# A change to a kernel

A Trainium2 kernel in raw Bass. Each change is traced through the code before it is run; then its result is given, and at the end why.

## The inputs

From the reference program:

~~~python
D_MODEL = 1024
BATCH = 1
SEQ = 256
DEPTH = 2
CHUNK = 64
N_META = 16
Q_BLOCK = 128
EPS = 1e-5
N_A_LAYERS = DEPTH // 2
N_B_LAYERS = DEPTH - N_A_LAYERS
DIFF_HEAD_DIM = 64
DIFF_HEADS = D_MODEL // (2 * DIFF_HEAD_DIM)
DIFF_V_DIM = 2 * DIFF_HEAD_DIM
ROPE_THETA = 500000.0
ROT_DIM = DIFF_HEAD_DIM // 4
MLA_HEADS = D_MODEL // 64
MLA_NOPE = 64
MLA_ROPE = 32
MLA_V = 64
Q_LORA = 3 * D_MODEL // 8
KV_LORA = D_MODEL // 4
MLA_ROPE_THETA = 10000.0
D_FF = 128 * ((8 * D_MODEL // 3 + 127) // 128)
CONV_W = 3
HEAD_DIM = 64
N_HEADS_A = D_MODEL // (2 * HEAD_DIM)
N_HEADS_B = D_MODEL // (2 * HEAD_DIM)
N_KV_B = N_HEADS_B // 4
N_HEADS_C = D_MODEL // HEAD_DIM
WINDOW_B = 128
DILATION_PAIRS = ((128, 1), (512, 4), (2048, 16))
BLOCK = 128
D_FF_2 = 4 * D_MODEL
EPS_2 = 1e-6
EVEN_IN_WIDTH = 3 * N_HEADS_A * HEAD_DIM + N_HEADS_B * HEAD_DIM + 2 * N_KV_B * HEAD_DIM
EVEN_MIX_WIDTH = (N_HEADS_A + N_HEADS_B) * HEAD_DIM
ODD_MIX_WIDTH = N_HEADS_C * HEAD_DIM
def setup_inputs(seed=0):
    out = dict(first_inputs(seed))
    for name, value in second_inputs(seed + 1).items():
        if name != "x":
            out[name + "_2"] = value
    return out
def setup_inputs(seed=0):
    import zlib
    import numpy as np
    out = dict(_drawn_inputs(seed))
    spreads = {}
    factors = {'a_sub_norm': 2.834,
     'kv_norm': 8.0,
     'kv_a_norm': 8.0,
     'b_attn_norm': 8.0,
     'b_q_a_norm': 8.0,
     'ffn_norm': 2.823,
     'ffn_conv_b': 8.0,
     'g_mix_2': 4.286,
     'a_q_gain_2': 8.0,
     'a_k_gain_2': 8.0,
     'b_q_gain_2': 8.0,
     'b_k_gain_2': 8.0,
     'c_q_gain_2': 8.0,
     'c_k_gain_2': 8.0,
     'b_sinks_2': 24.304}
    for name, (base, spread) in spreads.items():
        noise = np.random.default_rng([zlib.crc32(name.encode()), seed]).standard_normal(out[name].shape)
        drawn = base * np.exp(spread * noise) if base else spread * noise
        out[name] = __import__('jax').numpy.asarray(drawn.astype(out[name].dtype))
    for name, factor in factors.items():
        out[name] = (out[name] * factor).astype(out[name].dtype)
    return out
~~~

## The kernel

This version passes the check below. Parts that the changes do not touch are left out, as marked.

~~~python
from contextlib import ExitStack
import numpy as np
import concourse.bass as bass
from concourse import mybir
F32 = mybir.dt.float32
F32R = mybir.dt.float32r
ALU = mybir.AluOpType
ACT = mybir.ActivationFunctionType
AX = mybir.AxisListType
ds = bass.ds
P = 128
D = 1024
META = 16
SEQ = 256
T = META + SEQ
KC = D // P
# ... lines 17 to 23 left out
BANK = 512
# ... lines 25 to 27 left out
NEG = -1e30
X2_AT = 19200
BIG = 3e38
def columns(*parts):
    at, where = 0, {}
# ... lines 33 to 36 left out
VEC, NVEC = columns(("kv", 8), ("b_attn", 8), ("ffn0", 8), ("ffn1", 8), ("final", 8),
# ... lines 38 to 40 left out
CST, NCST = columns(("ident", P), ("cosA", T), ("sinA", T), ("upper", P), ("heads", P), ("cosR", T),
# ... lines 42 to 102 left out
B_TURNED = 2 + BANK
# ... lines 104 to 109 left out
    before = None
# ... lines 111 to 114 left out
        st.slot0, st.turn, st.before = len(sizes), turn, before
# ... lines 116 to 158 left out
def program(nc, tokens, weights, vecs, consts, even_bias, forget_w, out):
    ST, SIZES = stages()
    NSLOTS = len(SIZES)
    with ExitStack() as ctx:
# ... lines 163 to 176 left out
        cst = sb("cst", NCST)
# ... lines 178 to 188 left out
        sq = sb("sq", T)
# ... lines 190 to 202 left out
        oA = overlay("A_", ("qk", 16 * T, F32), ("vT", 2 * T, F32), ("V", 2 * D, F32), ("Vm", D, F32), ("S", 4 * 416, F32),
                     ("PT", 2 * A_TURNED, F32), ("tmp", 4 * T, F32), ("shuf", 2 * T, F32), ("rot", 2 * T, F32),
                     ("cosr", T, F32), ("sinr", T, F32), ("sq", KC * T, F32), ("nsq", 2 * T, F32), ("ln", T, F32),
                     ("rcol", 4, F32), ("c2", 16, F32), ("mS", 256, F32), ("mP", 256, F32), ("PTq", 256, F32),
                     ("am", 64, F32))
        oA["y"], oA["rs"] = oA["sq"][:, 0:2 * T], oA["sq"][:, 2 * T:4 * T]
# ... lines 209 to 220 stand in the diff
                ("nln", 2 * SEQ, F32), ("nrs", 2 * SEQ, F32), ("rcol", 2, F32))
        oE = overlay("E_", ("qk", 13 * SEQ, F32), ("V", 2 * 640, F32), *PAIR, ("bias", 16 * 384, F32), ("es", 16, F32), ("vT", SEQ, F32))
        oO = overlay("O_", ("qk", 16 * SEQ, F32), ("V", 2 * D, F32), *PAIR, ("cs", SEQ, F32), ("z", 32, F32), ("az", 32, F32), ("lf", 2 * P, F32),
# ... lines 224 to 226 left out
        def bank(b, lo=0, n=BANK, parts=slice(0, P)):
            return ps[parts, b * BANK + lo:b * BANK + lo + n]
        def c_(name, lo=0, n=None, parts=slice(0, P)):
            at = CST[name] + lo
            return cst[parts, at:at + n]
# ... lines 232 to 251 left out
        b_gaps_clear, b_tails_clear, b_meta_placed = sem("b_gaps_clear"), sem("b_tails_clear"), sem("b_meta_placed")
# ... lines 253 to 256 left out
        f_summed, f_scaled, f_lned, f_exped, f_made = (sem(n) for n in ("f_summed", "f_scaled", "f_lned", "f_exped", "f_made"))
# ... lines 258 to 267 left out
        meta_scored, meta_exped, meta_dve = sem("meta_scored"), sem("meta_exped"), sem("meta_dve")
# ... lines 269 to 402 left out
        N, X = {}, {}
# ... lines 404 to 507 left out
        def from_raw(name):
            p = X[name]
# ... lines 510 to 534 left out
        def c_tile(m):
            return oB["c_hi"][:, m * T:m * T + T], oB["c_lo"][:, m * T:m * T + T]
        def b_at(n, e, t):
            return (n % 2 * 2 + e) * 416 + 144 * t
        def c_gain(m):
            return v_("kv_a", m) if m < 2 else v_("q_a", m - 2)
# ... lines 541 to 546 stand in the diff
            return atB.scored + (n - 4) // 2 * 2 + 2
        def a_block(kind, u):
            return [s for s, q in enumerate(ST["a_in"].seq) if q[2] == 8 * kind + u][0]
# ... lines 550 to 565 left out
        def _(sp):
            def load(st, i, j):
# ... lines 568 to 590 left out
                if isinstance(i, int) and s == 1:
# ... lines 592 to 595 left out
                    sp.dma_start(cst[:, 0:FIRST], consts[:, 0:FIRST]).then_inc(consts_first, 16)
                    return
                sp.dma_start(raw[:, at:at + n], row).then_inc(landed[s % RAW], 16)
                if isinstance(i, int) and s == 2:
                    sp.dma_start(cst[:, FIRST:NCST], consts[:, FIRST:NCST]).then_inc(consts_in, 16)
# ... lines 601 to 614 left out
        def _(pe):
# ... lines 616 to 622 left out
            def slot(st, i, j, first):
# ... lines 624 to 637 left out
                for c, b in order:
# ... lines 639 to 668 left out
                    mm = passes(target, s, slice(w0, w0 + st.mw), xs, kc == 0, kc == st.spg * st.kcs - 1)
# ... lines 670 to 685 left out
            def mixed_part(st, s, c):
# ... lines 687 to 709 left out
                if kind == "qk":
                    mm = passes(bank(bank_of(st, s), 0, st.n), at, slice(w0, w1), x, c == 0, c == KC - 1)
                else:
# ... lines 713 to 716 left out
                    mm = pe.matmul(to, x[1], w_hi[:, at + w0:at + w1], start=False, stop=c == KC - 1)
                if c == KC - 1:
                    mm.then_inc(done, 1)
# ... lines 720 to 745 left out
            def latent_block(st, s, cs=None):
# ... lines 747 to 750 left out
                mm, last_half = None, None
                for c in range(kcs) if cs is None else cs:
# ... lines 753 to 778 left out
                    if kind != "v":
                        mm = passes(to, slot_at, slice(w0, w0 + width), x, c == 0, c == kcs - 1)
                        continue
                    rows = slice(0, P if m < 4 else META)
                    x = [v[:, m // 2 * P:m // 2 * P + rows.stop] for v in x]
                    to = bank(bank_of(st, s), 0, 512, rows)
                    pe.matmul(to, x[0], w_parts[0], start=c == 0, stop=False)
                    pe.matmul(to, x[0], w_parts[1], start=False, stop=False)
                    mm = pe.matmul(to, x[1], w_parts[0], start=False, stop=c == kcs - 1)
                if cs is None or kcs - 1 in cs:
                    mm.then_inc(done, 1)
            def latent_sum(b, blocks):
                pe.wait_ge(lat_added, 1 if blocks[0] == 0 else 3)
                lo = latent_first("c", blocks[0])
                for m in blocks:
                    mm = pe.matmul(bank(b, lo, T - lo), ones[:, :], oB["sq"][:, m * T + lo:m * T + T], start=m == blocks[0], stop=m == blocks[-1])
                mm.then_inc(f_summed, 1)
            def turn_factors():
                pe.wait_ge(f_made, 4)
                ident = cst[0:16, CST["ident"]:CST["ident"] + 16]
                for i, (f, lo) in enumerate(((oB["fk"], 0), (oB["fq"], META))):
# ... lines 800 to 806 stand in the diff
                pe.wait_ge(freedA, freed_a(a.st, latent("n", max(n, 1))))
                pe.wait_ge(q_copied, n + 1)
                if n == 0:
                    pe.wait_ge(kr_clear, 2)
                    pe.wait_ge(kr_placed, 32)
                if n == 1:
                    pe.wait_ge(freedA, freed_a(a.st, latent("v", 4)))
# ... lines 814 to 823 stand in the diff
                    for t, (col, nk) in enumerate(((0, 144), (144, T))):
                        mm = pe.matmul(bank(score_bank(n, e), col, nk), stacked("Q", n, e, META + t * P, P), stacked("K", n, e, 0, nk),
                                       start=True, stop=True)
                mm.then_inc(scored, 1)
            def latent_turn(a, n):
# ... lines 829 to 833 left out
                for e in range(2):
                    for to, at in ((192, b_at(n, e, 0) + P), (384, b_at(n, e, 1) + 2 * P)):
                        pe.transpose(bank(5 + e, to, P, slice(0, META)), oB["S"][:, at:at + META], c_("ident", 0, P))
                for e in range(2):
                    q0, q1 = b_at(n, e, 0), b_at(n, e, 1)
                    for to, at in ((0, q0), (128, q1), (320, q1 + P)):
                        tr = pe.transpose(bank(5 + e, to, P), oB["S"][:, at:at + P], c_("ident", 0, P))
                tr.then_inc(turned, 1)
            def latent_mix(a, n):
# ... lines 843 to 845 left out
                pe.wait_ge(b_meta_placed, n // 2 + 1)
# ... lines 847 to 849 left out
                for k, (v, keys, lo, cols, to) in enumerate((("V", P, 0, 258, 0), ("V", P, 258, 192, 66), ("Vm", 80, 450, 64, 194))):
                    for e in range(2):
                        at, f = (n % 2 * 2 + e) * B_TURNED + lo, k % 2 * D + vc + 64 * e
                        mm = pe.matmul(bank(7, to, cols, slice(64 * e, 64 * e + 64)), oB[v][0:keys, f:f + 64],
                                       oB["PT"][0:keys, at:at + cols], start=k == 0, stop=k == 2)
                mm.then_inc(mixed, 1)
# ... lines 856 to 877 left out
            def out_head(st, a, steps):
                pieces = [(b, c) for b in range(4) for c in range(4)] + [(b, c) for c in range(4, 8) for b in range(4)]
                for i, (b, c) in enumerate(pieces):
                    mm = out_part(st, a, b, c)
                    if a.name == "A" and (b, c) == (3, 3):
                        mm.then_inc(slot0_read, 1)
                    if i in PLACES[a.name]:
                        steps(PLACES[a.name].index(i))
                for half in range(2):
                    for b in range(4, 8):
                        for c in range(4 * half, 4 * half + 4):
                            mm = out_part(st, a, b, c)
                    if half == 0:
                        mm.then_inc(slot_read, 1)
            def out_part(st, a, k, c):
# ... lines 893 to 897 left out
                if c == 0:
# ... lines 899 to 901 left out
                    elif k < 4:
                        pe.wait_ge(maxed, a.maxed + 4 * PAIRS)
                        if a.name == "B":
                            pe.wait_ge(meta_scored, PAIRS // 2)
# ... lines 906 to 911 left out
                mm = passes(bank(bank_of(st, k), 0, st.n), s, slice(w0, w0 + P), operand(c, st.n), c == 0, c == KC - 1)
                if c == KC - 1:
                    mm.then_inc(done, 1)
# ... lines 915 to 922 left out
            def turn_rstd(a):
# ... lines 924 to 927 left out
                for t in range(2):
                    tr = pe.transpose(bank(2, t * P, P), over_t[:, t * P:t * P + P], c_("ident", 0, P))
# ... lines 930 to 943 left out
            def turn_bv(a):
                pe.wait_ge(freedD, freed_d(a.st, 5))
                pe.wait_ge(n_ln, a.head + 4)
                for t in range(2):
                    tr = pe.transpose(bank(2, t * P, P), a.o["vT"][:, t * P:t * P + P], c_("ident", 0, P))
                tr.then_inc(bv_turned, 1)
            def pair_scores(a, n):
# ... lines 951 to 961 left out
                for t, (col, nk) in enumerate(((0, P), (P, SEQ))):
                    for e in range(2):
                        p = slice(64 * e, 64 * e + 64)
                        mm = pe.matmul(bank(3 + e, col, nk), a.o["qk"][p, q + t * P:q + t * P + P], a.o["qk"][p, k:k + nk],
                                       start=a.name == "E", stop=a.name == "E" or t == 1)
                mm.then_inc(scored, 1)
            def pair_turn(a, n):
# ... lines 969 to 974 left out
                for e in range(2):
                    at = (n % 2 * 2 + e) * 384
                    for b in range(3):
                        tr = pe.transpose(bank(5 + e, b * P, P), a.o["S"][:, at + b * P:at + b * P + P], c_("ident", 0, P))
                    tr.then_inc(turned, 1)
            def pair_mix(a, n):
# ... lines 981 to 988 left out
                for k, (lo, cols) in enumerate(((0, SEQ), (P, P))):
                    for e in range(2):
                        at, vc = (n % 2 * 2 + e) * 384 + k * SEQ, k * a.vwidth + v_at(a, n, e)
                        mm = pe.matmul(bank(7, n % 2 * SEQ + lo, cols, slice(64 * e, 64 * e + 64)), a.o["V"][:, vc:vc + 64],
# ... lines 993 to 1157 left out
        def _(act):
# ... lines 1159 to 1169 left out
            def first_square(c):
                act.activation(oA["sq"][:, c * T:c * T + T], hcol(c, 0, T), ACT.Square).then_inc(first_sq, 1)
# ... lines 1172 to 1220 left out
            def gated_tap(st, i, j):
# ... lines 1222 to 1225 left out
                act.activation(oF["conv"][:, cv:cv + n], oF["abuf"][:, ab:ab + n], ACT.Identity,
                               scale=vec[:, ds(i * 4 + at, 1)], bias=vec[:, ds(i * 4 + bias, 1)]).then_inc(tapped, 1)
# ... lines 1228 to 1305 left out
            def latent_stage(st, a, x):
                for s in range(1, a.end + 1):
# ... lines 1308 to 1317 left out
                    if s == 10:
                        act.wait_ge(f_turned, 1)
                        for to, i, by in ((oB["rk"], 0, 1.0), (oB["rq"], 1, -(96 ** -0.5))):
                            act.activation(to[:, 0:3].unsqueeze(2), bank(6, 48 * i, 48).rearrange("p (t c) -> p t c", t=3)[:, :, 0:1],
                                           ACT.Copy, scale=by).then_inc(f_stored, 1)
                    if s <= a.last and st.seq[s][1] in "nrv" and s not in st.d_blocks:
                        latent_store(st, s)
                    for g in range(PAIRS // 2):
                        if s == COPY_AT[g]:
                            for n in (2 * g, 2 * g + 1):
                                act.wait_ge(q_roped, n + 2)
                                act.activation(stacked("Q", n, 1, META - 2, SEQ + 2, slice(64, P)),
                                               stacked("Q", n, 0, META - 2, SEQ + 2, slice(64, P)), ACT.Copy).then_inc(q_copied, 1)
# ... lines 1331 to 1351 left out
            def latent_split(st, s):
# ... lines 1353 to 1355 left out
                act.activation(oB["sq"][:, s * T + lo:s * T + T], src_ps, ACT.Square).then_inc(sq_made, 1)
                act.activation(c_tile(s)[0][:, lo:T], src_ps, ACT.Copy, scale=c_gain(s)).then_inc(latent_hi, 1)
            def factor(q):
                act.wait_ge(f_scaled, q + 1)
                lo = latent_first("c", 2 * q)
                act.activation(ln_v[:, lo:T], xn[:, 2 * T + lo:3 * T], ACT.Ln, scale=1.0 / (384 if q else 256), bias=eps[:, 0:1]).then_inc(f_lned, 1)
                act.wait_ge(f_lned, q + 1)
                to = oB["fq" if q else "fk"]
                act.activation(to[:, lo:T], ln_v[:, lo:T], ACT.Exp, scale=-0.5).then_inc(f_exped, 1)
            def latent_store(st, s):
# ... lines 1366 to 1368 left out
                if kind == "n":
# ... lines 1370 to 1372 left out
                    for e in range(2):
                        op = act.activation(stacked("Q", m, e, lo, T - lo, slice(0, 64)), bank(b, lo, T - lo, slice(64 * e, 64 * e + 64)), ACT.Copy)
# ... lines 1375 to 1380 left out
                if kind == "v":
                    act.wait_ge(f_stored, 1)
                    t, at = m // 2, m % 2 * 512
                    if t < 2:
                        act.activation(oB["V"][:, t * D + at:t * D + at + 512], bank(b), ACT.Copy, scale=oB["rk"][:, t:t + 1])\
                           .then_inc(freedA, 1)
                    else:
                        act.wait_ge(vm_clear, 1)
                        act.activation(oB["Vm"][0:META, at:at + 512], bank(b, 0, 512, slice(0, META)), ACT.Copy,
                                       scale=oB["rk"][0:META, 2:3]).then_inc(freedA, 1)
            def latent_pt(a, n):
# ... lines 1392 to 1394 left out
                for e in range(2):
                    at = (n % 2 * 2 + e) * B_TURNED + 2
                    op = act.activation(oB["PT"][:, at:at + BANK], bank(5 + e), ACT.Copy)
                op.then_inc(pt_out, 1)
            def latent_probs(a, n):
# ... lines 1400 to 1402 left out
                for e in range(2):
                    for t, (col, nk) in enumerate(((0, 144), (144, T))):
                        at, k = b_at(n, e, t), 4 * n + 2 * t + e
                        view = oB["S"][:, at:at + nk]
                        act.activation(view, view, ACT.Exp, scale=oB["rq"][:, t:t + 1], bias=oB["nb"][:, k:k + 1],
# ... lines 1408 to 1417 stand in the diff
                    if half == 0:
                        act.wait_ge(landed[slot_at % RAW], 16 * (slot_at // RAW + 1))
                    part(slot_at, half)
            def second_rstd():
                n = N["mix0"]
                act.wait_ge(second, 2)
                act.activation(ln_v[:, 0:SEQ], xn[:, 0:SEQ], ACT.Ln, scale=1.0 / D, bias=eps[:, 1:2]).then_inc(lned, 1)
                act.wait_ge(lned, n.lned + 1)
                act.activation(rstd2[:, :], ln_v[:, 0:SEQ], ACT.Exp, scale=-0.5).then_inc(rstd_made, 1)
# ... lines 1427 to 1430 left out
            def forget_step(s):
                if s == 4:
                    act.wait_ge(gate_d, 4)
                    act.activation(oO["az"][:, :], oO["az"][:, :], ACT.Exp, scale=-1.0).then_inc(gate_a, 1)
                    act.wait_ge(gate_a, 3)
                    act.activation(oO["az"][:, :], oO["az"][:, :], ACT.Ln, bias=1.0).then_inc(gate_a, 1)
                if s == 6:
                    act.wait_ge(summed_up, 1)
                    act.activation(oO["c2"][:, P:P + SEQ], bank(7, 0, SEQ), ACT.Copy, scale=-8.0)
                    act.activation(oO["c2"][:, 0:P], bank(7, 0, P), ACT.Copy, scale=-8.0).then_inc(gate_a, 1)
            def turned_rstd(a):
                act.wait_ge(rcol_turned, a.rcol_turned + 1)
                act.activation(a.o["rcol"][:, 0:2].unsqueeze(2),
# ... lines 1444 to 1452 left out
            def head_rstd(a, u):
# ... lines 1454 to 1457 left out
                act.activation(a.o["nln"][:, b:b + SEQ], bank(head_bank(u), 0, SEQ), ACT.Ln, scale=1.0 / 64,
                               bias=eps[:, 1:2]).then_inc(n_ln, 1)
# ... lines 1460 to 1462 left out
                act.activation(a.o["nrs"][:, b:b + SEQ], a.o["nln"][:, b:b + SEQ], ACT.Exp, scale=-0.5).then_inc(n_rs, 1)
            def pair_v(a, s):
# ... lines 1465 to 1468 left out
                act.activation(a.o["V"][:, t * a.vwidth + lo:t * a.vwidth + lo + w], bank(bank_of(a.st, s), 0, w), ACT.Copy,
                               scale=a.o["rcol"][:, t:t + 1]).then_inc(freedA, 1)
            def pair_pt(a, n):
# ... lines 1472 to 1475 left out
                act.activation(a.o["PT"][:, at:at + 384], bank(6, 0, 384), ACT.Copy).then_inc(pt2_out, 1)
            def pair_probs(a, n):
                for e in range(2):
                    for t, (col, nk) in enumerate(((0, P), (P, SEQ))):
# ... lines 1480 to 1482 left out
                        act.activation(view, view, ACT.Exp, scale=-1.0, bias=nmax[:, k:k + 1],
                                       accum_out=den[:, k:k + 1]).then_inc(exped, 1)
                if a.name == "E" and n < 4:
                    act.wait_ge(sunk, n + 1)
                    es = oE["es"][:, 4 * n:4 * n + 4]
                    act.activation(es, es, ACT.Exp).then_inc(es_made, 1)
# ... lines 1489 to 1491 left out
            def norm_rstd(n):
                act.wait_ge(summed, n.summed + 1)
                act.activation(ln_v[:, 0:n.n], bank(4, 0, n.n), ACT.Ln, scale=1.0 / n.dim,
                               bias=eps[:, n.eps:n.eps + 1]).then_inc(lned, 1)
                act.wait_ge(lned, n.lned + 1)
                act.activation(n.over[:, 0:n.n], ln_v[:, 0:n.n], ACT.Exp, scale=-0.5).then_inc(rstd_made, 1)
            def heads_stage(st, a, x):
                for s in range(a.end + 1):
# ... lines 1500 to 1515 left out
                    for u in pair_at(TURN_AT, a, s):
# ... lines 1517 to 1520 left out
                        act.activation(oA["PT"][:, at:at + BANK], bank(5), ACT.Copy).then_inc(pt_out, 1)
# ... lines 1522 to 1555 left out
            def values_out(a, u):
# ... lines 1557 to 1561 left out
                for t in range(2):
                    op = act.activation(oA["V"][:, t * D + u * P:t * D + u * P + P], bank(2, t * P, P), ACT.Copy,
                                        scale=oA["rcol"][:, t:t + 1])
                op.then_inc(v_out, 1)
            def sub_rstd(a, u):
                act.wait_ge(a_summed, u + 1)
                act.activation(oA["ln"][:, :], bank(2, 0, T), ACT.Ln, scale=1.0 / P, bias=eps[:, 0:1]).then_inc(a_lned, 1)
# ... lines 1569 to 1571 left out
                act.activation(oA["rs"][:, u % 2 * T:u % 2 * T + T], oA["ln"][:, :], ACT.Exp, scale=-0.5).then_inc(a_rsed, 1)
            def first_probs(a, u):
                for m in range(2):
                    for t, nk in enumerate((144, T)):
# ... lines 1576 to 1578 left out
                        act.activation(view, view, ACT.Exp, scale=-1.0, bias=nmax[:, k:k + 1],
                                       accum_out=den[:, k:k + 1]).then_inc(exped, 1)
                act.wait_ge(a_meta_shifted, u + 1)
                view = oA["mS"][0:META, 32 * u:32 * u + 32]
                act.activation(view, view, ACT.Exp, scale=64 ** -0.5).then_inc(a_meta_exped, 1)
            def lambdas():
# ... lines 1585 to 1587 left out
                act.activation(lam[:, 2:4], lam[:, 0:2], ACT.Exp).then_inc(act_meta, 1)
# ... lines 1589 to 1591 left out
            p = X["a_attn"]
            for c in range(KC):
                if c % 2 == 0:
                    act.wait_ge(tokens_in[c // 2], 16)
                act.activation(x_hi[:, c * T:c * T + T], hcol(c, 0, T), ACT.Copy, scale=gain_of(p, 0, c)).then_inc(x_rounded, 1)
                if c == 3:
                    first_square(0)
                    first_square(1)
                for q in [q for q in range(4) if FIRST_AT[q] == c]:
                    first_quarter(q)
            first_quarter(4)
# ... lines 1603 to 1612 stand in the diff
            norm_rstd(N["ffn0"])
            linear(ST["in0"])
            linear(ST["out0"])
# ... lines 1616 to 1637 left out
        def _(dve):
            def split(s0, i, half):
                n = SIZES[s0] if not isinstance(i, int) else SIZES[s0 + 4 * i]
                ge(dve, hi_made, i, 8, 2 * s0 + half + 1)
                part(s0, half, n)
# ... lines 1643 to 1647 left out
            def part(s0, half, n):
# ... lines 1649 to 1697 left out
            def residual(st, i, pb, k):
                ge(dve, done, i, pb * st.step, st.turn + (k + 1) * st.step)
                view = h[:, ds(i * (pb * T) + H0 + k * T + st.first, st.n)]
                add = bank(bank_of(st, k * st.step), 0, st.n)
                if st.spg == 2:
# ... lines 1703 to 1707 left out
                    part = rt[:, (k % 2) * T:(k % 2) * T + st.n]
                    dve.tensor_tensor(part, add, by, ALU.mult).then_inc(unscaled, 1)
                    ge(dve, unscaled, i, pb, st.unscaled + k + 1)
                    add = part
# ... lines 1712 to 1802 left out
            def out_stage(st):
# ... lines 1804 to 1809 left out
                for k in range(4):
                    raw_lo(X[name], 0, k)
# ... lines 1812 to 1814 left out
                for k in range(5, 8):
                    residual(st, 0, 4, k)
                    raw_lo(X[name], 0, k - 1)
                whole(n0 + 5, 0)
                raw_lo(X[name], 0, 7)
                whole(n0 + 5, 1)
            def whole(slot_at, half):
                dve.wait_ge(hi_made, 2 * slot_at + half + 1)
                part(slot_at, half, SIZES[slot_at])
            def latent_stage(st, a, x):
                for s in range(1, a.end + 1):
                    later_parts(SPLIT_D, 2 * s)
# ... lines 1827 to 1834 stand in the diff
                    if 2 <= s <= 4:
                        latent_rest(st, s)
                    if s in (3, 5):
                        dve.wait_ge(f_summed, 1 if s == 3 else 2)
                        dve.wait_ge(f_made, 1)
# ... lines 1840 to 1846 left out
                    if s <= a.last and st.seq[s][1] == "k":
                        dve.wait_ge(done, st.turn + s + 1)
                        dve.wait_ge(f_made, 2)
# ... lines 1850 to 1852 left out
                        for e in range(2):
                            rows = slice(64 * e, 64 * e + 64)
                            op = dve.tensor_tensor(stacked("K", m, e, 0, T, slice(0, 64)), bank(bank_of(st, s), 0, T, rows), oB["fk"][rows, :], ALU.mult)
                        op.then_inc(freedD, 1)
                    if s == latent("v", 3):
                        dve.wait_ge(done, st.turn + s + 1)
                        dve.tensor_scalar(oB["V"][:, D + 512:2 * D], bank(bank_of(st, s)), oB["rk"][:, 1:2], None, ALU.mult)\
                           .then_inc(freedD, 1)
                    if s in (4, 6):
                        dve.wait_ge(f_exped, 1 if s == 4 else 2)
                        f, lo = oB["fk" if s == 4 else "fq"], latent_first("c", 0 if s == 4 else 2)
# ... lines 1864 to 1871 stand in the diff
                        latent_norm(a, n)
                    r = s - 2 if s < 12 else s
                    if s <= a.last and st.seq[r][1] == "r":
# ... lines 1875 to 1891 left out
            def later_parts(where, at):
                for i, place in enumerate(where):
                    if place == at:
                        slot_at, half = LATE_PARTS[i]
                        dve.wait_ge(hi_made, 2 * slot_at + half + 1)
                        part(slot_at, half, SIZES[slot_at])
# ... lines 1898 to 1903 left out
            def rope(st, s):
# ... lines 1905 to 1917 left out
                if kind == "kr":
                    dve.tensor_tensor(oB["kr"][:, :], shuf, tmp, ALU.add).then_inc(q_roped, 1)
# ... lines 1920 to 1922 left out
                for i in range(2):
                    rows = slice(64 * i, 64 * i + 64)
                    dve.tensor_tensor(stacked("Q", 2 * m + i, 0, lo, T - lo, slice(64, P)), shuf[rows], tmp[rows], ALU.add).then_inc(q_roped, 1)
            def latent_maxima(a, n):
                dve.wait_ge(scored, a.scored + n + 1)
                if n >= 2:
                    dve.wait_ge(turned, a.turned + n - 1)
                if n % 2:
# ... lines 1931 to 1938 stand in the diff
                        dve.tensor_tensor_reduce(oB["S"][:, at:at + nk], bank(score_bank(n, e), col, nk), c_("mask1", col, nk), -1.0, BIG,
                                                 ALU.add, ALU.min, nmax[:, k:k + 1]).then_inc(maxed, 1)
                dve.wait_ge(maxed, a.maxed + 4 * n + 4)
                if n == 0:
                    dve.wait_ge(f_stored, 2)
                four = lambda v: v[:, 4 * n:4 * n + 4].rearrange("p (t e) -> p t e", t=2)
                dve.scalar_tensor_tensor(four(oB["nb"]), four(nmax), -1.0, oB["rq"][:, 0:2].unsqueeze(2).broadcast_to([P, 2, 2]),
                                         ALU.mult, ALU.mult).then_inc(biased, 1)
# ... lines 1947 to 1957 stand in the diff
                dve.wait_ge(exped, a.exped + 4 * (n + 1))
                dve.reciprocal(rden[:, k], den[:, k]).then_inc(rdened, 1)
                dve.wait_ge(rdened, a.rdened + n + 1)
                for e in range(2):
                    for t, nk in enumerate((144, T)):
                        view = oB["S"][:, b_at(n, e, t):b_at(n, e, t) + nk]
                        op = dve.tensor_scalar(view, view, rden[:, 4 * n + 2 * t + e:4 * n + 2 * t + e + 1], None, ALU.mult)
                op.then_inc(normed, 1)
# ... lines 1966 to 1977 stand in the diff
                    part(slot_at, half, SIZES[slot_at])
            def rebase(c):
                view = hcol(c, META, SEQ)
# ... lines 1981 to 1996 left out
            def forget_step(s):
                def heads(tile, t):
                    return tile[:, 16 * t:16 * t + 16].unsqueeze(1).broadcast_to([P, 4, 16])
# ... lines 2000 to 2004 left out
                if s == 4:
# ... lines 2006 to 2008 left out
                    dve.tensor_tensor(z, parts[:, :, 0:16], vec[:, VEC["forget"]:VEC["forget"] + 16].unsqueeze(1).broadcast_to([P, 2, 16]),
                                      ALU.add).then_inc(gate_sum, 1)
                    dve.wait_ge(gate_sum, 1)
                    dve.tensor_tensor(z, parts[:, :, 16:32], z, ALU.add).then_inc(gate_d, 1)
# ... lines 2013 to 2046 left out
            def pair_maxima(a, n):
# ... lines 2048 to 2052 left out
                for e in range(2):
                    for t, (col, nk) in enumerate(((0, P), (P, SEQ))):
# ... lines 2055 to 2062 left out
                        dve.tensor_tensor_reduce(a.o["S"][:, at:at + nk], bank(3 + e, col, nk), table, -(64 ** -0.5), start,
                                                 ALU.add, ALU.min, nmax[:, k:k + 1]).then_inc(maxed, 1)
# ... lines 2065 to 2073 left out
                dve.tensor_copy(a.o["PT"][:, at:at + 384], bank(5, 0, 384)).then_inc(pt_out, 1)
# ... lines 2075 to 2205 left out
                dve.scalar_tensor_tensor(oA["mP"][0:META, 32 * u:32 * u + META], m3[:, 1, :], lam[0:META, 5:6], m3[:, 0, :],
                                         ALU.mult, ALU.add).then_inc(a_meta, 1)
# ... lines 2208 to 2259 left out
        def _(pool):
            def squares(n, ready, at, step=1, with_gain=False):
                if n.summed:
                    pool.wait_ge(summed, n.summed)
                for c in range(n.chunks):
# ... lines 2265 to 2277 left out
                    pool.tensor_tensor(sq[:, 0:n.n], view, view, ALU.mult).then_inc(squared, 1)
                    pool.wait_ge(squared, n.squared + c)
                    pool.tensor_tensor(acc[:, 0:n.n], acc[:, 0:n.n], sq[:, 0:n.n], ALU.add).then_inc(ssq, 1)
                    if c == n.chunks - 1 and n.halved is not None:
                        halves(n)
                    if with_gain:
# ... lines 2284 to 2286 left out
                        pool.tensor_tensor(acc2[:, :], acc2[:, :], hg, ALU.add).then_inc(finals, 1)
# ... lines 2288 to 2297 left out
            pool.memset(oA["mP"][0:32, :], 0.0).then_inc(set_up, 1)
            for half in range(2):
                pool.memset(oA["PT"][:, half * A_TURNED:half * A_TURNED + META], 0.0).then_inc(gaps_clear, 1)
            pool.memset(oA["Vm"][0:80, :], 0.0).then_inc(gaps_clear, 1)
            for i in range(2):
# ... lines 2303 to 2305 left out
                to = oA["sq"][:, 2 * T:4 * T]
                pool.tensor_tensor(to, to, oA["sq"][:, (2 * i + 4) * T:(2 * i + 6) * T], ALU.add).then_inc(first_added, 1)
            for s in range(1, atA.end + 1):
                for u in pair_at(NORM_AT, atA, s):
# ... lines 2310 to 2313 left out
                    pool.tensor_copy(oA["PT"][0:META, at:at + META], oA["PTq"][0:META, 32 * u:32 * u + META]).then_inc(meta_placed, 1)
# ... lines 2315 to 2319 left out
            pool.memset(oB["Vm"][0:80, :], 0.0).then_inc(vm_clear, 1)
            pool.memset(oB["PTq"][0:32, :], 0.0).then_inc(vm_clear, 1)
            for n, (m, c) in enumerate(((0, 1), (2, 3), (2, 4))):
# ... lines 2323 to 2326 left out
                to = oB["sq"][:, m * T + lo:m * T + T]
                pool.tensor_tensor(to, to, oB["sq"][:, c * T + lo:c * T + T], ALU.add).then_inc(lat_added, 1)
            pool.wait_ge(done, ST["b_in"].turn + 6)
            pool.wait_ge(lat_added, 3)
            keys = oB["K"][:, :].rearrange("p (n e t) -> p n e t", n=4, e=2)
            for e in range(2):
                pool.memset(keys[96 - 32 * e:P - 32 * e, :, e, :], 0.0).then_inc(kr_clear, 1)
            pool.wait_ge(kr_clear, 2)
            pool.memset(oB["PT"][:, :].rearrange("p (h c) -> p h c", h=4)[:, :, 0:2], 0.0).then_inc(b_gaps_clear, 1)
            pool.wait_ge(q_roped, 1)
            for e in range(2):
# ... lines 2338 to 2350 stand in the diff
            for g in range(4):
                pool.dma_start(oE["bias"][:, g * 4 * 384:(g + 1) * 4 * 384].rearrange("p (h c) -> p h c", h=4),
                               even_bias[4 * g:4 * g + 4].rearrange("h p c -> p h c")).then_inc(bias_in[g], 16)
# ... lines 2354 to 2359 left out
def pack_weights(w):
    ST, SIZES = stages()
    packed = np.zeros((len(SIZES), P, SLOT), np.float32)
    for st in ST.values():
        m = w[st.name]
        for j in range(st.slots):
# ... lines 2366 to 2382 left out
            block, part = divmod(j, st.spg)
            lo = block * st.per * st.mw
            rows = slice(part * st.kcs * P, (part + 1) * st.kcs * P)
            sub = m[rows, lo:lo + st.width[j]].reshape(st.kcs, P, st.width[j])
# ... lines 2387 to 2395 left out
    for at, kind, n, _, _ in LATENT:
# ... lines 2397 to 2415 left out
def constants():
    cst = np.zeros((P, NCST), np.float32)
# ... lines 2418 to 2441 left out
    bias = np.zeros((16, P, 384), np.float32)
# ... lines 2443 to 2447 left out
        bias[u] = both(np.where(b > NEG, 8 * b, NEG))
    return cst, bias[[u for n in range(4) for u in (8 + n, 12 + n)] + list(range(8))]
def pack_vectors(i):
    vec = np.zeros((P, NVEC), np.float32)
    def put(name, a, at=0):
# ... lines 2453 to 2471 left out
def kernel(**inputs):
# ... lines 2473 to 2495 left out
    cst, bias = constants()
# ... lines 2497 to 2506 left out
~~~

## The check

Each version is built for the chip and then run in the instruction-level simulator with its race detector on. The run must end, and the outputs must be finite and agree with the reference within bounds. A version can fail by a data race, a semaphore race, a deadlock, NaN or inf, wrong values, a read of memory that it has not written, or a refusal by the build. The simulator fills memory that was never written with NaN and refuses most reads of bytes that still belong to an earlier tile. The race detector takes semaphore waits and drains, with what follows from them, as order. Queue order serves between TensorE's matmuls and transposes, except in the row-tile case below; on another engine it does not order a compute instruction's write after an earlier compute instruction's read, whatever the distance. It also counts as data races, when nothing orders them, two engines on one PSUM bank and 32-partition quadrant, reads included; two matmuls from different row tiles of one tiling mode into one bank and quadrant; and two Pool instructions in which different Q7 cores both read or both write the same 16 partitions, the cores being counted from each operand's start partition. A wait on an engine's compute instruction covers its earlier compute instructions. Most reads of SBUF or PSUM bytes last written under another tensor's name are refused, padding included.

## Change 1, to the kernel above

~~~diff
--- before.py
+++ after.py
@@ -209,12 +209,12 @@
         oF = overlay("F_", ("g_hi", NF1 * T, F32R), ("g_lo", NF1 * T, F32R), ("abuf", 2 * (T + 2), F32),
                      ("conv", 2 * T, F32), ("silu", 2 * T, F32), ("gate", 2 * T, F32))
         oB = overlay("B_", ("K", 8 * T, F32), ("Q", 8 * T, F32), ("kr", T, F32), ("V", 2 * D, F32),
-                     ("Vm", D, F32), ("c_hi", 5 * T, F32R), ("c_lo", 5 * T, F32R), ("sq", 5 * T, F32), ("fm", 32, F32),
+                     ("Vm", D, F32), ("c_hi", 5 * T, F32R), ("c_lo", 5 * T, F32R), ("sq", 5 * T, F32), ("fm", 64, F32),
                      ("S", 4 * 416, F32),
                      ("tmp", 2 * T, F32),
                      ("shuf", 2 * T, F32), ("r2", T, F32), ("fk", T, F32), ("fq", T, F32),
-                     ("rk", 8, F32), ("rq", 4, F32), ("nb", 32, F32), ("mS", P, F32), ("mT", P, F32), ("mP", P, F32),
-                     ("PTq", P, F32), ("mx", 16, F32), ("PT", 4 * B_TURNED, F32))
+                     ("rk", 8, F32), ("rq", 4, F32), ("nb", 32, F32), ("mT", 256, F32), ("mP", 256, F32), ("mN", 512, F32), ("mm", 64, F32),
+                     ("PTq", 512, F32), ("mx", 16, F32), ("PT", 4 * B_TURNED, F32))
         oG = overlay("G_", ("g_hi", 32 * SEQ, F32R), ("g_lo", 32 * SEQ, F32R), ("relu", 2 * SEQ, F32),
                      ("gate", 2 * SEQ, F32), ("rsq", SEQ, F32))
         PAIR = (("S", 4 * 384, F32), ("PT", 4 * 384, F32), ("nsq", 3 * SEQ, F32), ("nsq_hi", 3 * SEQ, F32R), ("nsq_lo", 3 * SEQ, F32R),
@@ -541,6 +541,9 @@
         def stacked(name, n, e, lo=0, cols=T, rows=slice(0, P)):
             at = (n % 4 * 2 + e) * T + lo
             return oB[name][rows, at:at + cols]
+        def four_heads(name, n):
+            at = (n - 1) % 4 * 2 * T
+            return oB[name][:, at:at + 4 * T].rearrange("p (h t) -> p h t", h=4)
         def score_bank(n, e):
             return (3, 4, 2)[(2 * n + e) % 3]
         def stack_free(n):
@@ -800,7 +803,7 @@
                     for t in range(2):
                         pe.transpose(bank(6, 48 * i + 16 * t, 16), f[0:16, lo + t * P:lo + t * P + P], ident)
                 pe.transpose(bank(6, 32, 16, slice(0, 16)), oB["fk"][0:16, 2 * P:2 * P + META], ident)
-                tr = pe.transpose(bank(6, 80, 16, slice(0, 32)), oB["fm"][0:16, 0:32], ident)
+                tr = pe.transpose(bank(6, 80, 16, slice(0, 64)), oB["fm"][0:16, :], ident)
                 tr.then_inc(f_turned, 1)
             def latent_scores(a, n):
                 pe.wait_ge(freedD, freed_d(a.st, latent("k", max(n, 1))))
@@ -814,10 +817,10 @@
                 if n > 1:
                     pe.wait_ge(maxed, a.maxed + 4 * n - 4)
                 if n % 2:
-                    for e in range(2):
-                        for i in range(2):
-                            pe.matmul(bank(score_bank(n, 0), 416 + 4 * e + 2 * i, 2, slice(0, META)), stacked("K", n - 1 + i, e, 0, META),
-                                      stacked("Q", n - 1 + i, e, META - 2, 2), start=True, stop=True)
+                    keys, queries = four_heads("K", n), four_heads("Q", n)
+                    for c in range(2):
+                        pe.matmul(bank(score_bank(n, 0), 416, 64, slice(32 * c, 32 * c + 4)), queries[:, :, META - 2 + c],
+                                  keys[:, :, 0:META], start=True, stop=True)
                 for e in range(2):
                     if e and n:
                         pe.wait_ge(maxed, a.maxed + 4 * n - 2)
@@ -1408,10 +1411,10 @@
                                        accum_out=den[:, k:k + 1]).then_inc(exped, 1)
                 if n % 2:
                     b = n // 2
-                    act.wait_ge(meta_dve, 1 + 6 * b + 3)
-                    act.activation(oB["mP"][0:8, 32 * b:32 * b + META], oB["mT"][0:8, 32 * b:32 * b + META], ACT.Exp,
-                                   scale=oB["rq"][0:8, 2:3], bias=oB["mx"][0:8, 4 * b + 1:4 * b + 2],
-                                   accum_out=oB["mx"][0:8, 4 * b + 2:4 * b + 3]).then_inc(meta_exped, 1)
+                    act.wait_ge(meta_dve, 1 + 4 * b + 1)
+                    act.activation(oB["mP"][0:64, 64 * b:64 * b + 64], oB["mT"][0:64, 64 * b:64 * b + 64], ACT.Exp,
+                                   scale=oB["rq"][0:64, 2:3], bias=oB["mx"][0:64, 4 * b + 1:4 * b + 2],
+                                   accum_out=oB["mx"][0:64, 4 * b + 2:4 * b + 3]).then_inc(meta_exped, 1)
             def refill(st, s):
                 for slot_at, half in refills(st, s):
                     act.wait_ge(done, st.turn + s + 1)
@@ -1603,10 +1606,10 @@
             first_quarter(5)
             for c in range(2, 6):
                 first_square(c)
+            first_square(6)
+            first_square(7)
             act.wait_ge(landed[1], 16)
             part(1, 1)
-            first_square(6)
-            first_square(7)
             act.wait_ge(set_up, 3)
             heads_stage(ST["a_in"], atA, xA)
             out_stage(ST["a_o"])
@@ -1827,8 +1830,14 @@
                     if s == 1:
                         latent_rest(st, 0)
                         latent_rest(st, 1)
-                        dve.memset(oB["mS"][0:32, :], 0.0)
-                        dve.memset(oB["mP"][0:32, :], 0.0).then_inc(meta_dve, 1)
+                        dve.memset(oB["mT"][0:64, :], 0.0)
+                        dve.memset(oB["mN"][0:64, :], 0.0)
+                        dve.memset(oB["mx"][0:64, :], 0.0)
+                        for c in range(2):
+                            rows, own = slice(32 * c, 32 * c + 32), CST["ident"] + 32 * c
+                            op = dve.tensor_scalar(oB["mm"][rows, :].rearrange("p (h k) -> p h k", h=4),
+                                                   cst[rows, own:own + 4].unsqueeze(2).broadcast_to([32, 4, META]), -BIG, BIG, ALU.mult, ALU.add)
+                        op.then_inc(meta_dve, 1)
                         refill(st, 0)
                         dve.wait_ge(rstd_made, N["b_attn"].rstd + 1)
                         dve.tensor_tensor(oB["r2"][:, :], rstd[:, 0:T], rstd[:, 0:T], ALU.mult).then_inc(f_made, 1)
@@ -1864,8 +1873,8 @@
                         dve.tensor_tensor(f[:, lo:T], f[:, lo:T], rstd[:, lo:T], ALU.mult).then_inc(f_made, 1)
                         if s == 6:
                             dve.wait_ge(f_made, 3)
-                            dve.tensor_copy(oB["fm"][0:16, :].rearrange("p (d t) -> p d t", t=2),
-                                            f[0:16, META - 2:META].unsqueeze(1).broadcast_to([16, 16, 2])).then_inc(f_made, 1)
+                            dve.tensor_copy(oB["fm"][0:16, :].rearrange("p (t d) -> p t d", t=2),
+                                            f[0:16, META - 2:META].unsqueeze(2).broadcast_to([16, 2, 32])).then_inc(f_made, 1)
                     if s == KR_AT:
                         rope(st, 5)
                     for n in pair_at(NORM_AT, a, s):
@@ -1931,8 +1940,11 @@
                     b = n // 2
                     if b == 0:
                         dve.wait_ge(meta_dve, 1)
-                    dve.tensor_scalar(oB["mS"][0:META, 32 * b:32 * b + 8], bank(score_bank(n, 0), 416, 8, slice(0, META)), -1.0, None, ALU.mult)\
-                       .then_inc(meta_scored, 1)
+                    for c in range(2):
+                        rows = slice(32 * c, 32 * c + 4)
+                        op = dve.tensor_tensor_reduce(oB["mT"][rows, 64 * b:64 * b + 64], bank(score_bank(n, 0), 416, 64, rows), oB["mm"][rows, :],
+                                                      -1.0, BIG, ALU.add, ALU.min, oB["mx"][rows, 4 * b:4 * b + 1])
+                    op.then_inc(meta_scored, 1)
                 for e in range(2):
                     for t, (col, nk) in enumerate(((0, 144), (144, T))):
                         at, k = b_at(n, e, t), 4 * n + 2 * t + e
@@ -1947,11 +1959,7 @@
                 if n % 2:
                     b = n // 2
                     dve.wait_ge(meta_scored, b + 1)
-                    dve.transpose(oB["mT"][0:32, 32 * b:32 * b + 32], oB["mS"][0:32, 32 * b:32 * b + 32]).then_inc(meta_dve, 1)
-                    dve.wait_ge(meta_dve, 1 + 6 * b + 1)
-                    dve.tensor_reduce(oB["mx"][0:8, 4 * b:4 * b + 1], oB["mT"][0:8, 32 * b:32 * b + META], AX.X, ALU.min).then_inc(meta_dve, 1)
-                    dve.wait_ge(meta_dve, 1 + 6 * b + 2)
-                    dve.scalar_tensor_tensor(oB["mx"][0:8, 4 * b + 1:4 * b + 2], oB["mx"][0:8, 4 * b:4 * b + 1], -1.0, oB["rq"][0:8, 2:3],
+                    dve.scalar_tensor_tensor(oB["mx"][0:64, 4 * b + 1:4 * b + 2], oB["mx"][0:64, 4 * b:4 * b + 1], -1.0, oB["rq"][0:64, 2:3],
                                              ALU.mult, ALU.mult).then_inc(meta_dve, 1)
             def latent_norm(a, n):
                 k = slice(4 * n, 4 * n + 4)
@@ -1966,12 +1974,13 @@
                 if n % 2:
                     b = n // 2
                     dve.wait_ge(meta_exped, b + 1)
-                    dve.reciprocal(oB["mx"][0:8, 4 * b + 3:4 * b + 4], oB["mx"][0:8, 4 * b + 2:4 * b + 3]).then_inc(meta_dve, 1)
-                    dve.wait_ge(meta_dve, 1 + 6 * b + 4)
-                    part = oB["mP"][0:8, 32 * b:32 * b + META]
-                    dve.tensor_scalar(part, part, oB["mx"][0:8, 4 * b + 3:4 * b + 4], None, ALU.mult).then_inc(meta_dve, 1)
-                    dve.wait_ge(meta_dve, 1 + 6 * b + 5)
-                    dve.transpose(oB["PTq"][0:32, 32 * b:32 * b + 32], oB["mP"][0:32, 32 * b:32 * b + 32]).then_inc(meta_dve, 1)
+                    dve.reciprocal(oB["mx"][0:64, 4 * b + 3:4 * b + 4], oB["mx"][0:64, 4 * b + 2:4 * b + 3]).then_inc(meta_dve, 1)
+                    dve.wait_ge(meta_dve, 1 + 4 * b + 2)
+                    dve.tensor_scalar(oB["mN"][0:64, P * b:P * b + P].rearrange("p (h k) -> p h k", h=4)[:, :, 0:META],
+                                      oB["mP"][0:64, 64 * b:64 * b + 64].rearrange("p (h k) -> p h k", h=4),
+                                      oB["mx"][0:64, 4 * b + 3:4 * b + 4], None, ALU.mult).then_inc(meta_dve, 1)
+                    dve.wait_ge(meta_dve, 1 + 4 * b + 3)
+                    dve.transpose(oB["PTq"][0:64, P * b:P * b + P], oB["mN"][0:64, P * b:P * b + P]).then_inc(meta_dve, 1)
             def refill(st, s):
                 for slot_at, half in refills(st, s):
                     dve.wait_ge(hi_made, 2 * slot_at + half + 1)
@@ -2338,13 +2347,16 @@
                 rows = slice(64 + 32 * e, 96 + 32 * e)
                 pool.dma_start(keys[rows, :, e, :], oB["kr"][rows, :].unsqueeze(1).broadcast_to([32, 4, T])).then_inc(kr_placed, 16)
             for b in range(PAIRS // 2):
-                pool.wait_ge(meta_dve, 1 + 6 * (b + 1))
+                pool.wait_ge(meta_dve, 1 + 4 * (b + 1))
                 if b:
                     pool.wait_ge(mixed, atB.mixed + 2 * b)
                 else:
                     pool.wait_ge(b_gaps_clear, 1)
-                pool.tensor_copy(oB["PT"][0:META, :].rearrange("p (n e c) -> p n e c", n=2, e=2)[:, :, :, 0:2],
-                                 oB["PTq"][0:META, 32 * b:32 * b + 8].rearrange("p (e n c) -> p n e c", n=2, e=2)).then_inc(b_meta_placed, 1)
+                for c in range(2):
+                    own = oB["PTq"][32 * c:32 * c + META, P * b:P * b + P].rearrange("p (h r) -> p h r", h=4)
+                    for h in range(4):
+                        op = pool.tensor_copy(oB["PT"][0:META, h * B_TURNED + c:h * B_TURNED + c + 1], own[:, h, h:h + 1])
+                op.then_inc(b_meta_placed, 1)
             residual_squares(N["ffn1"], ST["b_o"])
             squares(N["final"], freedD, ST["out1"].freed["D"], ST["out1"].step, with_gain=True)
             pool.wait_ge(done, ST["e_in"].turn)
~~~

### Trace

1. Hunks in order.
 - Overlay B: `fm` 32→64, `mS` removed, `mT`/`mP` 128→256, new `mN` 512 and `mm` 64, `PTq` 128→512.
 - `four_heads`: a four-head view of `K`/`Q`.
 - `turn_factors`: the `fm` transpose writes 64 partitions of bank 6, cols 80..95.
 - `latent_scores`: two matmuls into rows 0..3 and 32..35, cols 416..479 of a score bank.
 - `latent_probs`: rows 0..63, 64 columns, new `meta_dve` count.
 - ACT start: two squares moved ahead of a wait.
 - DVE setup: `mT`, `mN`, `mx` cleared, `mm` built from `ident`.
 - `fm` copy: layout (t d).
 - `latent_maxima`: `tensor_tensor_reduce` with `mm` into `mT` and `mx`.
 - Bias: transpose and reduce removed.
 - `latent_norm`: reciprocal, scale into `mN`, transpose to `PTq`.
 - Pool: 8 one-column copies per b.

2. Space. New overlay B in fp32 words: K+Q 4352, kr 4624, V 6672, Vm 7696, c_hi/c_lo/sq 11776, fm 11840, S 13504, tmp and shuf 14592, r2/fk/fq 15408, rk/rq/nb 15452, mT/mP 15964, mN 16476, mm 16540, PTq 17052, mx 17068, PT (4·514 = 2056) 19124. This is below `X2_AT = 19200`, the only printed constant that looks like a limit. Closes as far as the print goes.

3. Views. For n=1, `four_heads` starts at (0)·2T and spans 4T, giving heads (n even,e0),(e1),(n odd,e0),(e1). For n=3 it starts at 4T and ends at 8T, inside `K`. n=7 gives 6%4=2, the same place. The stationary operand is 128×4 and the moving one is 4×16=64 columns. Row 32c+h' holds the score of query META-2+c of head h' against 16 keys of each head h at column 16h+k. Only h=h' is wanted.

4. PSUM. The second ordinary score ends at 144+272=416; the meta block ends at 480, below 512. c=0 lands in quadrant 0 and c=1 in quadrant 1. Each is one complete group, so the later `start=True` of ordinary scores clears bits but not data, as the Trainium skill states on its PSUM page. The DVE reads after `scored`, on the last matmul of that n. Closes.

5. `rq` rows. `fm[0:16, 32t+d] = f[META-2+t]`, so after transposing, partition 32c+d of bank 6 col 80 holds the factor of query c. `to[:, 0:3]` stores it in `rq[:,2]`, and rows 0..63 are now meaningful. `latent_maxima` waits `f_stored` 2 at n=0. Closes.

6. Semaphore `meta_dve`. Setup gives 1. Per b: bias +1, reciprocal +1, scale +1, transpose +1. ACT waits 1+4b+1, reached after the bias. The scale waits 1+4b+2 after the reciprocal, the transpose 1+4b+3, Pool 1+4(b+1). For b=0: 2, 3, 4, 5; for b=3: 14, 15, 16, 17. NORM for b must precede the bias of b+1 for the counts to map exactly; the DVE stage order is partly left out, but the old scheme needed the same order with six per b. The removed waits served only the removed transpose and reduce; the bias reads `mx` after `meta_scored`, which sits on the second reduce and covers the first.

7. Initialisation. `mT`, `mN`, `mx` rows 0..63 are cleared and `mm` written before `meta_dve` 1; the b=0 reduce waits for 1. Rows 4..31 and 36..63 of `mT` stay 0, so their exponents are exp(0)=1, sum 64: finite. `mN` columns 16..31 of each head stay 0. The transpose takes two 32-row by four 32-column blocks, so `PTq[32c+k, P·b+32h+r] = mN[32c+r, P·b+32h+k]`. Pool takes `own[:, h, h]`, row 32c+h, head h: the right element. Destination `h * B_TURNED + c` is right as well, h being n%2*2+e.

8. Pool legality. Input starts at partition 32 for c=1, output at 0, each 16 partitions; counted from each operand's start both are the first core, so writes come from one core. The `PTq` memset on Pool comes before Pool's later `kr_clear`, which PE waits for (`kr_clear, 2`) before `scored`, so it precedes the DVE transposes. Closes.

9. First squares: `hcol` chunks 6 and 7 are waited for by `tokens_in` in the c loop, and `landed[1]` guards only `part(1, 1)`. Closes.

10. Does the mask work with the sign of the reduce? `mm` is `ident * (-BIG) + BIG`: own head 1·(−3e38)+3e38 = 0, other heads +3e38. The reduce is `-1.0, BIG, ALU.add, ALU.min`. Two readings: (in0+in1)·scale, or in0·scale+in1. Under the second, others become +3e38 and the min ignores them. Under the first, others become −3e38 and the min takes them.

11. Printed code decides between them. `pair_maxima` uses scale `-(64 ** -0.5)`, i.e. −1/8, with `ALU.add`, and the even table is built by `np.where(b > NEG, 8 * b, NEG)`. Then (s+8b)·(−1/8) = −(s/8+b), and `pair_probs` takes `scale=-1.0, bias=nmax`, giving exp(s/8+b−max). Masked entries become +1.25e29, ignored by the min and exponentiated to 0. With in0·scale+in1 the result would be −s/8+8b, wrong in sign and factor. The line choosing `table` and the body of `both` are left out, but the factor 8 makes sense only if the scale follows the add. So the first reading holds.

12. Consequence for the meta block. For b=0, c=0, row h: own columns hold −s; the other 48 hold −(s+3e38) = −3e38, finite. `mx[4b]` = min = −3e38. Bias = 3e38·rq, with rq negative since `by` is `-(96 ** -0.5)`. In the Exp, others get rq·(−3e38)+3e38·rq, which cancels to 0 when the product is rounded first: value 1, sum 48. Own columns get rq·(−s)+3e38·rq, hugely negative: value 0. The reciprocal is 1/48 and own probabilities are 0.

13. Pool copies exactly those own columns, so `PT` columns for queries META-2 and META-1 are zeros for all heads. The attention output of these two positions is 0 in layer B. They feed `b_o` and then the width-3 convolution of the next ffn, which mixes them into the first sequence tokens; `ffn_conv_b` and the gains are enlarged, so the deviation is visible.

14. Could it be NaN instead? If |rq| exceeded about 1.13, the bias would overflow; rq is a product of inverse rms values over 9.8, with gains of 8 enlarging the divided quantity, so this looks unlikely. A fused affine with one rounding could leave a residual near 1e29 and give inf or an empty sum; the Trainium skill describes such an fma on the chip, but the simulator's rounding is not printed. Finite wrong values are likelier.

15. Ranking: the mask sign is certain on every schedule. Counts, space, banks and layouts close. The forecast is wrong values at the first tokens, with NaN or inf as the second possibility.

Verdict before the run: it gives wrong values (chance of passing: 12 in 100).

### Result

The version produced NaN or inf.

~~~text
NonfiniteError: dt.float32@B_mT_set:[[256, 64], [1, 64]]_acted has 192 nonfinite elements, 4.6875%
~~~

## Trying a fix

Step 12 found the inverted mask, and step 14 the unrounded residual: the 192 nonfinite elements over `B_mT` match one query's four rows times 48 foreign columns. `mm` must hold 0 for the own head and a large negative number elsewhere, made positive by the reduce's -1.0.

~~~diff
--- before.py
+++ after.py
@@ -1837,5 +1837,5 @@
                             rows, own = slice(32 * c, 32 * c + 32), CST["ident"] + 32 * c
                             op = dve.tensor_scalar(oB["mm"][rows, :].rearrange("p (h k) -> p h k", h=4),
-                                                   cst[rows, own:own + 4].unsqueeze(2).broadcast_to([32, 4, META]), -BIG, BIG, ALU.mult, ALU.add)
+                                                   cst[rows, own:own + 4].unsqueeze(2).broadcast_to([32, 4, META]), -NEG, NEG, ALU.mult, ALU.add)
                         op.then_inc(meta_dve, 1)
                         refill(st, 0)
~~~

The own head gets 1e30 - 1e30 = 0 and a foreign head -1e30. After the reduce foreign columns hold +1e30, so the minimum comes from own scores; the negative `rq` then sends foreign exponents to 0 without overflow. Counts and space do not change. The remaining risk is a fault hidden behind this first NaN or inf, in the scale, the transpose or the eight Pool copies, or in their race order. Chance of passing: 84 in 100.

The patched version passed the check.

The run confirms the swapped signs and the smaller constant together; it does not test either alone, and the patched version was not run on a chip. The patch cures the fault: own-head columns still get 0, foreign ones are now skipped by the minimum and vanish in the Exp. It adds no wait and gives up no part of the change. The printed code shows no other place to mend.

## Why change 1 failed

The rule is arithmetic: with a scale of -1.0 applied after the add, a mask meant to lose `ALU.min` must be negative before the scale. The factor in `np.where(b > NEG, 8 * b, NEG)` beside `-(64 ** -0.5)` points to that order, though the line that chooses `table` and the body of `both` are left out. The passing patch bears it out: with the scale applied to the scores alone, the foreign columns would have stayed at -1e30 and won the minimum. Before the change each head's keys met only that head's queries, so no mask was needed.

A chip would be harmed too: the minimum picks masked columns there, and the Trainium skill's ScalarE page gives the affine as one fma with a single rounding.

The trace in hindsight. The cause was reached, but the outcome went wrong in step 12: "which cancels to 0 when the product is rounded first". That rounding was assumed. Step 14 recalled the single rounding of the fused form and set it aside as the less likely case.

The numbers favour it. The spacing of fp32 near 3e38 is about 2e31, so rounding the bias leaves a residue on the order of 1e31 times |rq|. If positive, exp is inf. If negative, the foreign columns and the own ones are all 0, the accumulated sum is 0 and `dve.reciprocal` gives inf. Under a single rounding only a residue near zero stays finite, so NaN or inf should have led. One `rq` value serves all four heads of a query, which fits nonfinite rows for one query and none for the other. The count alone does not exclude the overflow of step 14: with |rq| above 1.13 for that query and the product rounded first, inf minus inf would give NaN in the same 48 columns. Both routes start from the inverted mask, and the patch removes both.

Step 13 reached its zeros in `PT` from the finite case. The patched version passed with the space, counts and Pool indices as the trace had recounted them, so no second fault was hidden.

To carry over. When a mask constant enters an add, scale and min, follow its sign through to the bias. If the mask itself can become the extremum, work the activation at that magnitude with a single rounding before calling the result finite.
